# A change to a kernel

A Trainium2 kernel in raw Bass for eight cores. Each change is traced through the code before it is run; then its result is given, and at the end why.

## The inputs

From the reference program:

~~~python
D_MODEL = 1024
BATCH = 1
SEQ = 512
DEPTH = 1
DEC_BATCH = 1
DEC_SEQ = 64
PAST_LEN = 128
CHUNK = 64
D_MIX = D_MODEL
D_A = D_MIX // 2
DK_A = 128
DV_A = 128
H_A = D_A // DV_A
A_CONV = 4
D_B = D_MIX // 4
B_BLOCKS = 4
B_BW = D_B // B_BLOCKS
B_CONV = 4
RG_C = 8.0
D_C = D_MIX - D_A - D_B
H_C = 4
DK_C = D_C // H_C
DV_C = D_C // H_C
N_MEM = 256
MEM_HEADS = 4
MEM_HEAD_DIM = D_MODEL // MEM_HEADS
D_FF = 2816
FFN_CONV = 3
RMS_EPS = 1e-6
IN_SIZES = (3 * D_A, D_A, H_A, H_A, D_B, D_B, H_C * DK_C, H_C * DK_C, D_C, D_C)
N_IN = sum(IN_SIZES)
kernel_name = "hybrid_gdn_rglru_hgrn2_stream_step"
~~~

The reference program's inputs, by name, type and shape, before any split over the cores:

~~~text
x_prompt: float32 [1, 512, 1024]
x_sample: float32 [1, 64, 1024]
cache_mem_k: float32 [1, 1, 256, 4, 256]
cache_mem_v: float32 [1, 1, 256, 4, 256]
state_a_conv: float32 [1, 1, 3, 1536]
state_a_S: float32 [1, 1, 4, 128, 128]
state_b_conv: float32 [1, 1, 3, 256]
state_b_h: float32 [1, 1, 256]
state_c_S: float32 [1, 1, 4, 64, 64]
state_ffn_conv: float32 [1, 1, 2, 5632]
mem_prompt: float32 [1, 256, 1024]
norm_mix: float32 [1, 1024]
w_in: float32 [1, 1024, 3592]
a_conv_w: float32 [1, 4, 1536]
a_A_log: float32 [1, 4]
a_dt_bias: float32 [1, 4]
a_norm: float32 [1, 128]
b_conv_w: float32 [1, 4, 256]
b_conv_b: float32 [1, 256]
b_w_r: float32 [1, 4, 64, 64]
b_b_r: float32 [1, 256]
b_w_i: float32 [1, 4, 64, 64]
b_b_i: float32 [1, 256]
b_lambda: float32 [1, 256]
c_lb_logits: float32 [1, 256]
c_norm: float32 [1, 64]
w_out: float32 [1, 1024, 1024]
norm_attn: float32 [1, 1024]
norm_mem: float32 [1, 1024]
w_q: float32 [1, 1024, 1024]
w_k: float32 [1, 1024, 1024]
w_v: float32 [1, 1024, 1024]
w_o: float32 [1, 1024, 1024]
norm_ffn: float32 [1, 1024]
w_up: float32 [1, 1024, 5632]
ffn_conv_w: float32 [1, 3, 5632]
ffn_conv_b: float32 [1, 5632]
w_down: float32 [1, 2816, 1024]
norm_final: float32 [1024]
~~~

## The kernel

This version passes the check below. Parts that the changes do not touch are left out, as marked.

~~~python
from contextlib import ExitStack
import concourse.bass as bass
from concourse import mybir
F32 = mybir.dt.float32
F32R = mybir.dt.float32r
U32 = mybir.dt.uint32
ALU = mybir.AluOpType
ACT = mybir.ActivationFunctionType
AX_X = mybir.AxisListType.X
CORES = 8
P = 128
D = 1024
KC = D // P
PROMPT = 512
SAMPLE = 64
L = PROMPT
TILES = L // P
OWN = TILES - 1
O0 = OWN * P
HALO = 2
KEEP = -(-PROMPT // (CORES - 1))
KEEP += KEEP % 2
W = KEEP + HALO
# ... lines 24 to 32 stand in the diff
N0 = L - N
FROM = N0 - O0
HEADS = 4
N_MEM = 256
D_FF = 2816
NF = D_FF // P
WIDE = 512
FB = D_FF // (WIDE // 2)
EPS = 1e-6
LEVELS = 7
class Steps:
    def __init__(self, sem, rounds):
        self.sem, self.value, self.made = sem, {}, 0
        for r, names in rounds:
            for name in names:
                assert (r, name) not in self.value, (r, name)
                self.value[(r, name)] = len(self.value) + 1
    def at(self, r, name):
        return self.sem, self.value[(r, name)]
    def did(self, r, name):
        self.made += 1
        assert self.value[(r, name)] == self.made, (r, name)
        return self.sem, 1
COL = {"mix": 0, "attn": 8, "ffn": 16, "mem": 24, "a_w": 32, "b_w": 80, "b_b": 88, "b_r": 90, "b_i": 92,
# ... lines 57 to 60 left out
OUTS = [("gates", 0)] + [("b_x", i) for i in range(2)] + [("k", i) for i in range(4)] + [("v", i) for i in range(4)]
# ... lines 62 to 65 left out
G_OF = {o: g for g, o in enumerate(OUTS)}
COLS = {kind: 2 * HEADS if kind == "gates" else P if kind in NARROW else 256 if kind == "c_g" else WIDE for kind, i in OUTS}
K_OF = {kind: min(KC, D // n) for kind, n in COLS.items()}
SLOTS = [(g, j) for g, (kind, i) in enumerate(OUTS) for j in range((NF if kind == "down" else KC) // K_OF[kind])]
FIRST_SLOT, LAST_SLOT = {}, {}
for _n, (_g, _j) in enumerate(SLOTS):
    FIRST_SLOT.setdefault(_g, _n)
    LAST_SLOT[_g] = _n
W_IN_COL = {"gates": 2048, "q": 0, "k": 512, "v": 1024, "z": 1536, "b_x": 2056, "bg_cq": 2312, "c_f": 2824,
            "c_i": 3080, "c_g": 3336}
RAW, HL = 4, 3
CONV = ("b_x", "k", "v")
CONV_BANK = 3
BLOCK_OF = {"k": 4, "v": 8}
ROWS_OF = {"q": N, "bg_cq": N, "z": N, "c_g": N, "w_out": W, "w_q": W, "w_o": W, "up": W, "down": W}
LATE = ("w_out", "w_q", "w_o", "up", "down")
FIRST_LATE = FIRST_SLOT[G_OF[("w_out", 0)]]
def splits(n):
    return OUTS[SLOTS[n][0]][0] in NARROW + ("w_k", "w_v")
SPLIT = [n for n in range(len(SLOTS)) if splits(n)]
NTH = {n: q for q, n in enumerate(SPLIT)}
SPLIT_BUFFER, SPLIT_BEFORE, SPLIT_AFTER, _last_use = {}, {}, {}, {}
for _n, _q in NTH.items():
    SPLIT_BUFFER[_n] = _q % HL
# ... lines 90 to 109 stand in the diff
_turn, _last = 0, {}
for _g, (_kind, _i) in enumerate(OUTS):
    if _kind in ("w_k", "w_v"):
        BANK[_g] = 0
        _used = (0, 1)
    elif _kind in ("q", "bg_cq", "z", "c_g"):
        BANK[_g] = int(_kind in ("bg_cq", "c_g"))
        TURN_BANK[_g] = 2
        _used = (BANK[_g],)
    elif _kind in LATE:
        BANK[_g] = _turn % 2
# ... lines 121 to 124 left out
        BANK[_g] = _i if _kind in ("c_f", "c_i") else _g % 3
# ... lines 126 to 137 left out
def mixer_tasks():
# ... lines 139 to 141 left out
    def task(name, items, pe, rest, after=(), behind=()):
# ... lines 143 to 146 left out
    for half in range(2):
        last = f"K{HALF * half + HALF - 1}"
        for ph in inverse_phases():
            pe, rest = {"c": (0, 2.4), "T5": (0.5, 1.0), "Y5": (0.5, 1.2), "T6": (1.0, 1.0), "Y6": (1.0, 1.0)}.get(ph, (0.9, 1.0 if ph[0] == "T" else 1.3))
# ... lines 151 to 153 left out
        own = int(c == OWN)
# ... lines 155 to 160 left out
    for c in range(TILES):
        for ph in hg_phases(c):
            pe, rest = {"v": (0.3, 1.2), "a0": (0.9, 0.1), "kd": (0, 2.0), "kdt": (0.3, 1.2), "o": (0.5 + 0.9 * (c == OWN), 2.0)}.get(
# ... lines 164 to 179 left out
MO_ORDER = (2, 0, 3, 1)
STEP_COST = {"w_k": 1.4, "w_v": 1.4, "c_g": 0.43, "c_i": 0.7}
def schedule():
    out = [("start",)]
    def parts(kind, i=0):
        g = G_OF[(kind, i)]
        got, low = [], []
        for n in range(FIRST_SLOT[g], LAST_SLOT[g] + 1):
            for k in range(K_OF[kind]):
                got += [("part", g, n, k)] + low
                low = []
            for m in [m for m in SPLIT if SPLIT_AFTER.get(m) == n]:
                if OUTS[SLOTS[m][0]][0] in ("w_k", "w_v"):
# ... lines 193 to 198 stand in the diff
    def turned(kind, i=0):
        g = G_OF[(kind, i)]
        return [("rows", g)], [("turn", g), ("post", g)]
    def period(kind, i, within, after):
        got = posted(kind, i)
        return got[:4] + within + got[4:] + after
    def posted(kind, i):
        got = parts(kind, i)
        n = max(n for n, x in enumerate(got) if x[0] == "part") + 1
        return got[:n] + [("post", G_OF[(kind, i)])] + got[n:]
    first, got = parts("gates"), posted("b_x", 0)
# ... lines 210 to 238 left out
    while tasks:
        able = [name for name, (items, pe, rest, after, behind) in tasks.items()
                if all(ready.get(x, now + 1) <= now for x in after) and all(x in ready for x in behind)]
        if able:
            items, pe, rest, after, behind = tasks.pop(able[0])
# ... lines 244 to 254 left out
    def cut(items, *at):
        got, n = [[]], 0
        for x in items:
            if len(got) <= len(at) and n == at[len(got) - 1] and x[0] == "part":
                got.append([])
            n += x[0] == "part"
            got[-1].append(x)
        return got
# ... lines 263 to 267 left out
    turn, post = turned("w_q", 0)[1]
    out += a + [turn] + b + [post, ("att", 0, "s"), ("att", 0, "exp")] + c + [("att", 0, "norm")] + d
    out += [("att", 0, "pt")] + e + turned("w_q", 1)[0] + [("att", 0, "pv0")]
    turn, post = turned("w_q", 1)[1]
    out += [turn, post, ("att", 0, "pv1"), ("att", 1, "s"), ("att", 1, "exp")]
    a, b, c, d = cut(parts("w_o", 0), 2, 3, 4)
    out += a + [("att", 1, "norm")] + b + [("att", 1, "pt")] + c + [("att", 1, "pv0"), ("att", 1, "pv1")] + d + [("res", 2, 0)]
    a, b = cut(parts("w_o", 1), 2)
# ... lines 276 to 286 stand in the diff
    assert len(set(parts_of)) == len(parts_of) and sorted(parts_of, key=lambda x: x[1:3]) == sorted(parts_of)
    assert [x[1] for x in out if x[0] == "w" and x[2] == x[3] - 1] == SPLIT
    return out
LN_SCALE = -2.4260151319598084
def build(nc, x, cache_mem_k, cache_mem_v, state_a_conv, state_a_S, c_state, x_own, mem_prompt, mem_cols, b_w_diag, params,
# ... lines 292 to 294 left out
    with ctx:
        def sb(name, shape, dt=F32, into=ctx):
            return into.enter_context(nc.sbuf_tensor("t_" + name, shape, dt))
        def sem(name):
            return ctx.enter_context(nc.semaphore(name))
        x_pk = sb("x_pk", [P, 2, PACK])
        raw = sb("raw", [P, RAW, KC * P])
        ident = sb("ident", [P, P])
        ones = sb("ones", [P, P])
        half_ones = sb("half_ones", [P, P])
        upto_m = sb("upto_m", [P, P])
        lev = sb("lev", [P, LEVELS, P])
# ... lines 307 to 318 stand in the diff
        NS = sb("NS", [P, L])
        SQ = sb("SQ", [P, 2, L])
# ... lines 321 to 340 left out
        ckT = sb("ckT", [P, 2, L], into=mix_ctx)
# ... lines 342 to 352 left out
        hK = sb("hK", [P, 2, P], into=mix_ctx)
# ... lines 354 to 357 left out
        hQ, att = (xbT[:, i, :].rearrange("p (a b i) -> p a b i", a=2, b=2) for i in range(2))
# ... lines 359 to 366 left out
        late_ctx = ExitStack()
# ... lines 368 to 375 left out
        rows_f = sb("rows_f", [P, 2, PACK], into=late_ctx)
        f_tail = sb("f_tail", [P, FB, 4, HALO], into=late_ctx)
        last_raw = sb("last_raw", [P, LAST_RAW, KC * P], into=late_ctx)
# ... lines 379 to 385 stand in the diff
        pg = [ctx.enter_context(nc.psum_tensor(f"pg{i}", [P, 2, 512], F32)) for i in range(2)]
        pm = ctx.enter_context(nc.psum_tensor("pm", [P, 4, 512], F32))
        A, B, C, DD = (pm[:, i, :] for i in range(4))
# ... lines 389 to 395 left out
        def bank(b):
            return pg[b // 2][:, b % 2, :]
# ... lines 398 to 401 left out
        def hg_bank(l):
            return pg[1][:, 1, :] if l % 2 else DD
# ... lines 404 to 412 left out
        def q32(b):
            return slice(32 * b, 32 * b + 32)
# ... lines 415 to 420 left out
        def over(m, h):
            return m.unsqueeze(1).to_broadcast([m.shape[0], h, m.shape[1]])
# ... lines 423 to 428 left out
        def operand(kind, kk):
            if kind in LATE:
                return {"w_out": mixT, "w_o": qT, "down": F}.get(kind, xw)[:, kk, :]
# ... lines 432 to 439 stand in the diff
            i = BUFFER[n]
            return raw[:, i, :] if i < RAW else more_raw[:, i - RAW, :] if i < RAW + MORE_RAW else last_raw[:, i - RAW - MORE_RAW, :]
# ... lines 442 to 461 left out
        def by_k(ap, kind):
            return ap[:, 0:K_OF[kind] * COLS[kind]].rearrange("p (k n) -> p k n", k=K_OF[kind])
# ... lines 464 to 479 left out
        slot_done = sem("slot_done")
# ... lines 481 to 488 left out
        for kind in ("k", "v", "b_x"):
# ... lines 490 to 492 left out
        for kind in ("gates", "w_q", "bg_cq", "z", "c_g"):
            after_dve[kind] = ["evac"]
        for kind in ("w_k", "w_v"):
# ... lines 496 to 511 left out
        final_pool = Steps(sem("final_pool"), [(0, ["w"])])
# ... lines 513 to 528 left out
        def own(c, names):
            return names if c == OWN else []
# ... lines 531 to 557 left out
        hg_pe = Steps(sem("hg_pe"), [(c, ["v"] + own(c, [f"A{l}" for l in range(LEVELS + 1)]) + ["kd"] + own(c, ["o"]) + ["S"]
                                      + own(c, ["ss"])) for c in range(TILES)])
        hg_dve = Steps(sem("hg_dve"), [(c, own(c, ["q0", "dk1", "dq1"] + [
            x for l in range(1, LEVELS + 1) for x in [f"qa{l}", f"qb{l}", f"att{l - 1}"] + (
                [f"dk{l + 1}", f"dq{l + 1}"] if l < LEVELS else [f"att{l}"])]) + [
# ... lines 563 to 569 stand in the diff
        mem_act = Steps(sem("mem_act"), [(0, ["sq0", "sq1", "ln", "exp"])] + [(1 + k, ["col"]) for k in range(KC)])
        mems_act = Steps(sem("mems_act"), [(x, ["hi"]) for x in range(4)])
# ... lines 572 to 574 left out
        at_pe = Steps(sem("at_pe"), [(h, ["s", "t", "pv0", "pv1"]) for h in range(2)])
        at_dve = Steps(sem("at_dve"), [(h, ["max", "nmax", "rec", "norm", "o0", "o1"]) for h in range(2)])
# ... lines 577 to 583 stand in the diff
                for c in (2 * n, 2 * n + 1) if n < 2 else ():
                    sp.dma_start(x_nat[:, c, :], x[c * P:(c + 1) * P, :]).then_inc(x_loaded[c], 16)
# ... lines 586 to 589 left out
                if n == 5:
                    sp.dma_start(keepT[:], keep).then_inc(keep_loaded, 16)
                    sp.dma_start(keep_col[:], keep_rows).then_inc(keep_loaded, 16)
                    sp.dma_start(keep_win[:], keep_own).then_inc(keep_loaded, 16)
                    sp.dma_start(nat[:], mem_prompt.rearrange("(c p) d -> p c d", p=P)).then_inc(mem_loaded, 16)
                    sp.dma_start(memT[:], mem_cols).then_inc(mem_loaded, 16)
                if n == 7:
                    sp.dma_start(x_pk[:], x_own).then_inc(own_loaded, 16)
# ... lines 598 to 600 left out
                if n in (9, 10):
                    to, src, loaded = ((Kn, cache_mem_k, keys_loaded), (Vn, cache_mem_v, values_loaded))[n - 9]
# ... lines 603 to 623 left out
        def _(pe):
            def mm(out, lhsT, rhs, start=True, stop=True, within=False):
                return pe.matmul(out, lhsT, rhs, start=start, stop=stop, skip_group_check=within)
            def part(g, n, k):
# ... lines 628 to 667 left out
                elif kind in ("w_k", "w_v"):
                    if begins and kind == "w_k" and i == 0:
                        pe.wait_ge(*mems_pool.at(3, "lo"))
                    for t in range(2):
                        if begins and g > G_WK:
                            pe.wait_ge(*post_dve.at(PREV[g], f"evac{t}"))
                        mh, ml = (m[:, kk, t * P:(t + 1) * P] for m in (MH, ML))
                        mm(bank(t), mh, wh, begins, False)
                        mm(bank(t), mh, wl, False, False)
# ... lines 677 to 689 stand in the diff
                if kind in turned_kinds:
                    return rows_act.at(g, "rows")
# ... lines 692 to 696 left out
            def turn(g):
                kind, i = OUTS[g]
                pe.wait_ge(*rows_act.at(g, "rows"))
                if kind == "q":
                    pe.wait_ge(own_loaded, 16 * 2)
                    pe.wait_ge(const_ready, CONSTS)
                if kind == "bg_cq":
                    pe.wait_ge(*tap_dve.at(0, "tap3"))
                if kind == "z":
                    pe.wait_ge(*post_dve.at(G_OF[("bg_cq", 0)], "evac"))
                if kind == "up" and i >= 2:
                    pe.wait_ge(*post_dve.at(g - 2, "val2"))
# ... lines 709 to 716 stand in the diff
                    c = slice(j * P, (j + 1) * P)
                    if kind == "q":
                        q = mm(to[:, j * P:j * P + N], rows_q[0:N + PRE, c], turn_q[0:N + PRE, :])
# ... lines 720 to 722 left out
                    else:
                        q = pe.transpose(to[:, j * P:j * P + N], rows_m[0:N, c], ident[0:N, 0:N])
                q.then_inc(*turn_pe.did(g, "t"))
            def xt(s, b):
# ... lines 727 to 741 stand in the diff
                    pe.wait_ge(const_ready, EARLY_CONSTS)
                pe.wait_ge(x_loaded[c], 16)
# ... lines 744 to 748 left out
            def gate_rows(part):
                if part == 0:
# ... lines 751 to 753 left out
                    q.then_inc(*gate_pe.did(0, "turn"))
# ... lines 755 to 847 left out
            def gdn(c, p, ph):
# ... lines 849 to 884 left out
                elif ph == "o":
# ... lines 886 to 893 left out
                    each(lo, lambda h: T(KD_TMP[c % 2])[:, h, :], lambda h: T(7)[:, h, :]).then_inc(*did(c, "S"))
                elif ph == "ss":
                    pe.wait_ge(*dve.at(c, "S"))
                    pe.wait_ge(*act_.at(c, "osq"))
                    mm(lo, ones[:], T(8)).then_inc(*did(c, "ss"))
            def hg(c, ph):
# ... lines 900 to 902 left out
                if ph == "v":
                    pe.wait_ge(*post_act.at(G_OF[("c_i", 1)], "evac"))
# ... lines 905 to 908 left out
                    for i in range(2):
                        q = pe.transpose(d2[:, i, :], cvT[:, i, tile], ident[:])
# ... lines 911 to 917 stand in the diff
                    if l > 1:
                        pe.wait_ge(*hg_dve.at(c, f"att{l - 2}"))
# ... lines 920 to 926 stand in the diff
                    pe.wait_ge(*(hg_dve.at(c, f"att{LEVELS}") if c == OWN else hg_act.at(c, "v1")))
                    for i in range(2):
                        q = pe.transpose(d2[:, i, :], hK[:, i, :], ident[:])
                    q.then_inc(*hg_pe.did(c, "kd"))
                elif ph == "o":
                    pe.wait_ge(*hg_act.at(c, "kdt"))
                    if c == OWN:
                        pe.wait_ge(*hg_pool.at(c, "qe"))
# ... lines 935 to 939 left out
                        q.then_inc(*hg_pe.did(c, "o"))
# ... lines 941 to 948 left out
            def mix_out():
# ... lines 950 to 953 left out
            def kt(j):
# ... lines 955 to 966 left out
            def attention(h, ph):
# ... lines 968 to 983 left out
                elif ph in ("pv0", "pv1"):
# ... lines 985 to 988 left out
                    for d in range(2):
                        j = 4 * h + 2 * x + d
                        for t in range(2):
# ... lines 992 to 998 stand in the diff
        @block.vector
        def _(v):
# ... lines 1001 to 1004 left out
            def pasts():
                v.wait_ge(par_loaded, 16)
                for x, n, at in (("a", 12, 0), ("b", 2, 12)):
                    st = col(x + "_st", 0, PRE * n).rearrange("p (t n) -> p t n", t=PRE)
                    out, term = (past[:, i, :, at:at + n] for i in range(2))
                    for j in range(PRE):
                        w = over(col(x + "_w", j * n, n), PRE - j)
                        if j:
                            v.tensor_tensor(term[:, 0:PRE - j], st[:, j:PRE], w, ALU.mult).then_inc(*past_dve.did(x, f"m{j}"))
                            settle(past_dve)
                            v.tensor_tensor(out[:, 0:PRE - j], out[:, 0:PRE - j], term[:, 0:PRE - j], ALU.add).then_inc(*past_dve.did(x, f"j{j}"))
# ... lines 1016 to 1018 left out
            def x_(c):
# ... lines 1020 to 1027 left out
            def post(g):
# ... lines 1029 to 1035 left out
                if kind in ("w_k", "w_v"):
                    v.wait_ge(*mem_act.at(0, "exp"))
                    v.wait_ge(*((keys_loaded if kind == "w_k" else values_loaded), 16))
                    to, m = (Kn if kind == "w_k" else Vn), slice(i * WIDE, (i + 1) * WIDE)
# ... lines 1040 to 1074 left out
            def turned(g, kind, i):
                v.wait_ge(*turn_pe.at(g, "t"))
                pre = heads(turn_bank(g))
                if kind == "w_q":
                    if i == 0:
                        v.wait_ge(*mo_act.at(0, "st"))
                    v.tensor_copy(qT[:, 4 * i:4 * i + 4, :], by_rows(turn_bank(g))).then_inc(*post_dve.did(g, "evac"))
                elif kind == "bg_cq":
                    v.wait_ge(const_ready, CONSTS)
                    v.tensor_copy(cqT[:, :, FROM:P], pre[:, 2:4, 0:N])
                    v.tensor_copy(gateT[:], pre[:, 0:2, 0:N]).then_inc(*post_dve.did(g, "evac"))
                elif kind in ("z", "c_g"):
                    at, to = (0, zT) if kind == "z" else (HEADS * N, cgT)
                    if kind == "z":
                        v.wait_ge(*rgy_dve.at(0, "y"))
                    v.wait_ge(*turn_pe.at(G_OF[("c_g", 0)], "t"))
                    v.tensor_copy(to[:], turn_bank(g)[:, at:at + to.shape[1] * N].rearrange("p (h i) -> p h i", i=N)).then_inc(*post_dve.did(g, "evac"))
                else:
                    pre = by_rows(turn_bank(g))
                    at = slice(INJ - W0 - HALO, INJ - W0)
                    st = col("f_st", 8 * i, 8).rearrange("p (q t) -> p q t", q=4)
                    v.tensor_tensor(pre[:, :, at], pre[:, :, at], st, ALU.add).then_inc(*post_dve.did(g, "state"))
                    v.tensor_copy(f_tail[:, i], pre[:, :, W - HALO:W]).then_inc(*post_dve.did(g, "tail"))
                    settle(post_dve)
                    for half, acc in ((0, ug), (1, uv)):
                        for j in range(3):
                            if j:
                                settle(post_dve)
                            for b in range(2):
                                ch = half * NF + 2 * i + b
                                o, x_ = acc[:, i % 2, b, :], pre[:, 2 * half + b, j:j + KEEP]
                                c = (COL["f_w"], COL["f_w"] + 44, COL["f_w2"])[j] + ch
                                w = par[:, c:c + 1]
                                if j:
                                    q = v.scalar_tensor_tensor(o, x_, w, o, ALU.mult, ALU.add)
                                else:
                                    q = v.tensor_scalar(o, x_, w, col("f_b", ch), ALU.mult, ALU.add)
                            q.then_inc(*post_dve.did(g, ("gate", "val")[half] + str(j)))
                    v.wait_ge(*post_act.at(g, "silu"))
                    settle(post_dve)
                    v.tensor_tensor(F[:, 2 * i:2 * i + 2, HALO:W], ug[:, i % 2], uv[:, i % 2], ALU.mult).then_inc(*post_dve.did(g, "prod"))
            def tap(g, j):
# ... lines 1117 to 1120 left out
                for b in range(4):
                    o, x_, w = qT4[:, b, WIN:P], pre[:, b, N - W - PRE + j:N - PRE + j], par[:, COL["a_w"] + 12 * j + b:COL["a_w"] + 12 * j + b + 1]
# ... lines 1123 to 1130 left out
            def xt(s, b):
# ... lines 1132 to 1134 left out
                else:
                    v.wait_ge(slot_done, LAST_SLOT[G_WQ + 1] + 1)
# ... lines 1137 to 1139 left out
            def rstd(s):
# ... lines 1141 to 1144 left out
                if s == 2:
                    v.wait_ge(*rstd_dve.at(s, "rec"))
                    v.tensor_tensor(r, r, keep_win[:], ALU.mult).then_inc(*rstd_dve.did(s, "keep"))
# ... lines 1148 to 1156 stand in the diff
            def by_tile(ap):
                return ap.rearrange("p (c h) -> p c h", h=4)
            def gate_rows(part):
                if part == 0:
                    v.wait_ge(*gate_pe.at(0, "turn"))
# ... lines 1162 to 1165 left out
                    v.tensor_tensor(of_tile, both[:, :, 1, :], of_tile, ALU.add).then_inc(*gate_dve.did(0, "rows"))
# ... lines 1167 to 1189 left out
                    v.tensor_tensor(gv_(6), gv_(5), gv_(2), ALU.subtract).then_inc(*gate_dve.did(0, "kd"))
# ... lines 1191 to 1246 left out
                v.tensor_copy(h_own[:, i, :], rg_tmp(i)[:, N0:L]).then_inc(*rg_dve.did(3 + i, "own"))
# ... lines 1248 to 1342 left out
                def did(r, name):
                    return gdn_dve[p].did(r, name)
# ... lines 1345 to 1351 left out
                    v.tensor_tensor(T(KD_TMP[c % 2]), half_of(C, 0), cols(gv[:, 6, g2], P), ALU.mult).then_inc(*did(f"R{c}", "kd"))
# ... lines 1353 to 1385 left out
                def parts(ap, s):
                    return ap.rearrange("p i (b h r) -> p i b h r", h=2, r=s)
# ... lines 1388 to 1476 left out
        def _(act):
            def f(out, in_, fn, **kw):
                return act.activation(out, in_, fn, **kw)
# ... lines 1480 to 1499 left out
            def split(k):
                act.wait_ge(*feed_pe.at(0, f"x{k}"))
                act.wait_ge(mix_loaded, 16)
                f(XH[:, k, :], x_bank(k), ACT.Identity, scale=col("mix", k)).then_inc(*feed_act.did(0, f"hi{k}"))
            def x_(c):
                act.wait_ge(x_loaded[c], 16)
                r = rstd_tok[:, c:c + 1]
                f(tmp[:, 2 * c:2 * c + 2, :].rearrange("p a b -> p (a b)"), x_nat[:, c, :], ACT.Square, accum_out=r).then_inc(*norm_act.did(c, "sq"))
                act.wait_ge(*norm_act.at(c, "sq"))
                f(r, r, ACT.Sqrt, bias=EPS, scale=1.0 / D).then_inc(*norm_act.did(c, "sqrt"))
            def rows(g):
                kind, i = OUTS[g]
                act.wait_ge(slot_done, LAST_SLOT[g] + 1)
                if kind in LATE:
                    s = 1 if kind == "w_q" else 2
# ... lines 1515 to 1523 stand in the diff
                if kind in ("z", "c_g"):
                    act.wait_ge(*turn_pe.at(G_OF[("bg_cq" if kind == "z" else "z", 0)], "t"))
                to = rows_q if kind == "q" else rows_m
                f(to[0:nt, 0:COLS[kind]], bank(BANK[g])[0:nt, 0:COLS[kind]], ACT.Copy).then_inc(*rows_act.did(g, "rows"))
                if kind == "q":
                    act.wait_ge(*rows_act.at(g, "rows"))
                    act.dma_start(a_conv_out[:, 0:WIDE], rows_q[N - PRE:N, :]).then_inc(stored, 16)
            def post(g):
                kind, i = OUTS[g]
                if kind in CONV:
                    act.wait_ge(slot_done, LAST_SLOT[g] + 1)
# ... lines 1535 to 1538 left out
                    f(tails[:, at:at + 2 * step + 1:step], bank(BANK[g])[:, L - PRE:L], ACT.Copy).then_inc(*post_act.did(g, "tail"))
# ... lines 1540 to 1547 left out
                if kind in ("bg_cq", "z", "c_g"):
# ... lines 1549 to 1552 left out
                    else:
                        to = zT if kind == "z" else cgT
                        f(to[:], to[:], ACT.Silu).then_inc(*post_act.did(g, "silu"))
                if kind == "up":
                    act.wait_ge(*post_dve.at(g, "gate2"))
                    f(ug[:, i % 2], ug[:, i % 2], ACT.Silu).then_inc(*post_act.did(g, "silu"))
            def res(s, b):
# ... lines 1560 to 1573 stand in the diff
                    return
                f(r, total, ACT.Ln, bias=EPS, scale=1.0 / D).then_inc(*rstd_act.did(s, "ln"))
                act.wait_ge(*rstd_act.at(s, "ln"))
                f(r, r, ACT.Exp, scale=-0.5).then_inc(*rstd_act.did(s, "exp"))
# ... lines 1578 to 1586 stand in the diff
            def exps():
                act.wait_ge(par_loaded, 16)
                f(small[:, 44:48], col("row8", 0, 4), ACT.Exp).then_inc(*gate_act.did(0, "eA"))
                act.wait_ge(*rg_dve.at(0, "abs"))
                f(small[:, 50:52], small[:, 50:52], ACT.Exp, scale=-1.0).then_inc(*rg_act.did(0, "exp"))
                act.wait_ge(*hgp_dve.at(0, "e0"))
                f(small[:, 56:58], small[:, 56:58], ACT.Exp).then_inc(*hgp_act.did(0, "e"))
            def silu(g):
                kind, i = OUTS[g]
                act.wait_ge(*post_dve.at(g, "tap3"))
                to = kvT[:, BLOCK_OF[kind] - 4 + i, :]
                f(to, to, ACT.Silu).then_inc(*silu_act.did(g, "silu"))
            def gate_rows(part):
                if part == 0:
                    act.wait_ge(*gate_dve.at(0, "neg"))
                    f(gv_(4), gv_(4), ACT.Exp, scale=-1.0).then_inc(*gate_act.did(0, "exp"))
# ... lines 1603 to 1814 left out
        def _(pool):
            made = [0]
            def link(ins):
                ins.then_inc(const_ready, 1)
                made[0] += 1
                pool.wait_ge(const_ready, made[0])
# ... lines 1821 to 1864 left out
            def levels():
                link(pool.memset(lev[:], 0.0))
                for l in range(LEVELS):
# ... lines 1868 to 1871 left out
                    link(select(w, ALU.is_ge, 0.0, 0, [[-2 * s, nb], [0, s]], 1))
                    link(select(w, ALU.is_ge, 0.0, s - 1, [[2 * s, nb], [0, s]], -1))
# ... lines 1874 to 1879 stand in the diff
                if part == 2:
                    pool.wait_ge(keep_loaded, 16 * 3)
# ... lines 1882 to 1887 left out
            def own():
                pool.wait_ge(*feed_dve.at(0, f"lo{KC - 1}"))
                pool.tensor_tensor(XO[:], XH[:, :, N0:L].bitcast(F32), XL[:, :, N0:L].bitcast(F32), ALU.add).then_inc(*own_pool.did(0, "own"))
            def post(g):
                kind, i = OUTS[g]
                if kind in ("w_k", "w_v") and i == 1:
                    pool.wait_ge(*post_dve.at(g, "evac1"))
                    to, src = ((mem_k_out, Kn) if kind == "w_k" else (mem_v_out, Vn))
# ... lines 1896 to 1905 left out
            def late():
# ... lines 1907 to 1915 left out
            def inv(half, ph):
# ... lines 1917 to 1924 left out
                elif ph[0] == "T" and int(ph[1:]) + 1 < SMALL:
                    l = int(ph[1:])
                    if l > 1:
                        pool.wait_ge(*inv_pe[half].at(0, f"T{l - 1}"))
# ... lines 1929 to 1934 left out
            def hg(c, ph):
                tile = slice(c * P, (c + 1) * P)
                D_ = lambda name: hg_pool.did(c, name)
# ... lines 1938 to 1945 stand in the diff
                    def first(ap):
                        return ap.rearrange("p i (b h r) -> p i b h r", h=2, r=s)[:, :, :, 0, :]
                    pool.wait_ge(*hg_act.at(c, f"E{l}"))
                    pool.wait_ge(*hg_pe.at(c, f"A{l - 1}"))
                    pool.tensor_tensor(first(hK[:]), first(ckT[:, :, tile]), first(hE[:]), ALU.mult).then_inc(*D_(f"k{l}"))
                elif ph == "kd":
                    pool.wait_ge(*hg_act.at(c, "ek1"))
                    if c == OWN:
                        pool.wait_ge(*hg_pe.at(c, f"A{LEVELS}"))
                    pool.tensor_tensor(hK[:], ckT[:, :, tile], hE[:], ALU.mult).then_inc(*D_("kd"))
                elif ph == "kdt" and c == OWN:
                    pool.wait_ge(*hg_act.at(c, "eq"))
                    pool.tensor_tensor(hE[:], cqT[:], hE[:], ALU.mult).then_inc(*D_("qe"))
# ... lines 1959 to 1965 stand in the diff
                if what in handlers:
                    handlers[what](*args)
_STATES = ['cache_mem_k', 'cache_mem_v', 'state_a_conv', 'state_a_S', 'state_b_conv', 'state_b_h', 'state_c_S', 'state_ffn_conv']
_FLAT = {'cache_mem_k': (N_MEM, D), 'cache_mem_v': (N_MEM, D), 'mem_prompt': (N_MEM, D), 'state_a_S': (HEADS, P, P),
# ... lines 1970 to 1972 left out
_OUTS = [(P, 2 * PACK), (N_MEM, D), (N_MEM, D), (3, 1536), (HEADS, P, P), (3, 256), (256,), (HEADS, 64, 64), (P, FB * 4 * HALO)]
# ... lines 1974 to 1979 left out
def _ffn_packed(np, rows):
    return rows.reshape(HALO, 2, FB, 2, P).transpose(2, 1, 3, 0, 4)
# ... lines 1982 to 1992 stand in the diff
                    ("a_w", given["a_conv_w"]), ("b_w", given["b_conv_w"]), ("b_b", given["b_conv_b"]), ("b_r", given["b_b_r"]),
                    ("b_i", given["b_b_i"]), ("lam", given["b_lambda"]), ("lb", given["c_lb_logits"]), ("b_h", given["state_b_h"]),
# ... lines 1995 to 2002 left out
def _packed(np, given):
    out = np.zeros((len(SLOTS), P, KC * P), np.float32)
    for n, (g, j) in enumerate(SLOTS):
        kind, i = OUTS[g]
        nk, nc_ = K_OF[kind], COLS[kind]
        k0 = MO_ORDER[j] * nk if kind == "w_out" else j * nk
        w = given["w_in" if kind in W_IN_COL else {"up": "w_up", "down": "w_down"}.get(kind, kind)][0]
        rows = w[k0 * P:(k0 + nk) * P]
        if kind == "up":
            half = nc_ // 2
            rows = np.concatenate([rows[:, i * half:(i + 1) * half], rows[:, D_FF + i * half:D_FF + (i + 1) * half]], axis=1)
        else:
            c0 = W_IN_COL.get(kind, 0) + i * nc_
            rows = rows[:, c0:c0 + nc_]
        out[n, :, 0:nk * nc_] = rows.reshape(nk, P, nc_).transpose(1, 0, 2).reshape(P, nk * nc_)
    return out
def kernel(**inputs):
# ... lines 2020 to 2023 left out
    given = {k: _np.ascontiguousarray(v) for k, v in inputs.items()}
    given = {k: v.reshape(_FLAT.get(k, v.shape)) for k, v in given.items()}
# ... lines 2026 to 2029 left out
    for c in range(CORES):
# ... lines 2031 to 2034 left out
        keep = _np.concatenate([_np.zeros(L - n, xp.dtype), _np.ones(n, xp.dtype)])
        own = dict(given)
# ... lines 2037 to 2043 left out
        own["b_w_diag"] = _np.stack([_diag(_np, own["b_w_r"][0]), _diag(_np, own["b_w_i"][0])], axis=1)
        own["c_state"] = _diag(_np, own["state_c_S"])
# ... lines 2046 to 2056 stand in the diff
    for name, a in cores[0].items():
        args.append(nc.dram_tensor(name, a.shape, _mybir.dt.from_np(a.dtype), kind="ExternalInput").ap())
    for i, shape in enumerate(_OUTS):
        args.append(nc.dram_tensor(f"out_{i}_dram", shape, _mybir.dt.float32, kind="ExternalOutput").ap())
    build(nc, *args)
    r = _run(nc, cores, core_ids=list(range(CORES)))
    got = [[res[f"out_{i}_dram"] for i in range(len(_OUTS))] for res in r.results]
    for g in got:
        g[0], g[8] = _unpacked_rows(_np, g[0])[HALO:W], _ffn_rows(_np, g[8])
    rows = [got[c][0][max(0, KEEP - last[c]):] for c in range(sample_core)]
# ... lines 2067 to 2072 left out
~~~

## The check

Each version is built for the chip and then run in the instruction-level simulator with its race detector on. The run must end, and the outputs must be finite and agree with the reference within bounds. A version can fail by a data race, a semaphore race, a deadlock, NaN or inf, wrong values, a read of memory that it has not written, or a refusal by the build. The simulator fills memory that was never written with NaN and refuses most reads of bytes that still belong to an earlier tile. The race detector takes semaphore waits and drains, with what follows from them, as order. Queue order serves between TensorE's matmuls and transposes, except in the row-tile case below; on another engine it does not order a compute instruction's write after an earlier compute instruction's read, whatever the distance. It also counts as data races, when nothing orders them, two engines on one PSUM bank and 32-partition quadrant, reads included; two matmuls from different row tiles of one tiling mode into one bank and quadrant; and two Pool instructions in which different Q7 cores both read or both write the same 16 partitions, the cores being counted from each operand's start partition. A wait on an engine's compute instruction covers its earlier compute instructions. Most reads of SBUF or PSUM bytes last written under another tensor's name are refused, padding included.

## Change 1, to the kernel above

~~~diff
--- before.py
+++ after.py
@@ -24,9 +24,9 @@
 W0 = L - W
 WIN = W0 - O0
 B32 = P // 32
-ROW_BLOCKS = -(-W // 32)
-WP = 32 * ROW_BLOCKS
-PACK = ROW_BLOCKS * P
+TOP, REST = 64, 32
+WP = TOP + REST
+PACK_A, PACK = 2 * P, 3 * P
 INJ = L - SAMPLE
 PRE = 3
 N = W + PRE + 1
@@ -90,20 +90,20 @@
     SPLIT_BEFORE[_n] = _last_use.get(SPLIT_BUFFER[_n])
     _last_use[SPLIT_BUFFER[_n]] = _n
     if _q >= HL:
-        SPLIT_AFTER[_n] = max([SPLIT_BEFORE[_n]] * (SPLIT_BEFORE[_n] is not None) + [_n - RAW])
-OVER_XL, OVER_W, LAST_RAW = 4, 2 * HL, 14
+        SPLIT_AFTER[_n] = max([SPLIT_BEFORE[_n]] * (SPLIT_BEFORE[_n] is not None) + [_n - (RAW if _n < FIRST_SLOT[G_OF[("w_k", 0)]] else HL)])
+OVER_XL, OVER_W, LAST_RAW = 4, 2 * HL, 13
 MORE_RAW = OVER_XL + OVER_W
+FIRST_MEM = FIRST_SLOT[G_OF[("w_k", 0)]]
+assert (FIRST_LATE - FIRST_MEM) % (RAW + OVER_XL) == 0
 BUFFER, USED_BEFORE, _last_use = {}, {}, {}
 for _n in range(len(SLOTS)):
-    _r = (_n - FIRST_LATE) % (RAW + MORE_RAW + LAST_RAW)
-    if _n < FIRST_LATE:
+    _m = (_n - FIRST_MEM) % (RAW + OVER_XL) if _n < FIRST_LATE else (_n - FIRST_LATE) % (RAW + MORE_RAW + LAST_RAW)
+    if _n < FIRST_MEM:
         BUFFER[_n] = _n % RAW
-    elif _r < OVER_XL:
-        BUFFER[_n] = RAW + _r
-    elif _r < OVER_XL + RAW:
-        BUFFER[_n] = (FIRST_LATE + _r) % RAW
+    elif _m < OVER_XL:
+        BUFFER[_n] = RAW + _m
     else:
-        BUFFER[_n] = _r
+        BUFFER[_n] = (FIRST_MEM + _m) % RAW if _m < OVER_XL + RAW else _m
     USED_BEFORE[_n] = _last_use.get(BUFFER[_n])
     _last_use[BUFFER[_n]] = _n
 BANK, TURN_BANK, PREV = {}, {}, {}
@@ -193,6 +193,8 @@
                     low += [(x, m, piece, 2) for piece in range(2) for x in ("w", "low")]
                 else:
                     got += [("w", m, 0, 1), ("low", m, 0, 1)]
+            if kind in LATE and ((n - FIRST_SLOT[g]) % 4 == 3 or n == LAST_SLOT[g]):
+                got.append(("rest", g, n - (n - FIRST_SLOT[g]) % 4, n))
         return got + low
     def narrow(kind, i):
         return posted(kind, i) if kind in NARROW else parts(kind, i) + [("post", G_OF[(kind, i)])]
@@ -276,11 +278,13 @@
     out += a + [("xt", 2, 0)] + b + [("res", 2, 1)]
     late = [("xt", 2, 1), ("rstd", 2)]
     for i in range(FB):
-        a, b = cut(parts("up", i), 3)
-        out += a + late + b + turned("up", i)[0]
+        got = parts("up", i)
+        n = -1 if i else 3
+        out += got[:n] + late + got[n:] + turned("up", i)[0]
         late = turned("up", i)[1]
-    a, b, c = cut(parts("down", 0), 3, 6)
-    out += a + late[:1] + b + late[1:] + c
+    got = parts("down", 0)
+    n = [x[0] for x in got].index("rest")
+    out += got[:n] + late + got[n:]
     a, b, c = cut(parts("down", 1), 4, NF - 4)
     out += a + [("res", 3, 0)] + b + [("last",)] + c + [("res", 3, 1), ("rstd", 3), ("finish",)]
     parts_of = [x for x in out if x[0] == "part"]
@@ -307,12 +311,13 @@
         lev32 = sb("lev32", [P, SMALL, 32])
         ident32 = sb("ident32", [P, 32])
         same32 = sb("same32", [P, P])
+        same64 = sb("same64", [P, P])
         turn_q = sb("turn_q", [P, N])
-        rstd_col = sb("rstd_col", [P, 4, ROW_BLOCKS])
-        ssq = sb("ssq", [P, 4, 2, ROW_BLOCKS])
+        rstd_col = sb("rstd_col", [P, 4, 2])
+        ssq = sb("ssq", [P, 4, 2, 2])
         warm = sb("warm", [P, 1])
         rstd_tok = sb("rstd_tok", [P, TILES])
-        keep_win = sb("keep_win", [P, ROW_BLOCKS])
+        keep_win = sb("keep_win", [P, 2])
         par = sb("par", [P, PARS])
         keepT = sb("keepT", [P, L])
         keep_col = sb("keep_col", [P, TILES])
@@ -379,7 +384,7 @@
         rows_a = sb("rows_a", [P, 2, PACK], into=late_ctx)
         ug = sb("ug", [P, 2, 2, KEEP], into=late_ctx)
         uv = sb("uv", [P, 2, 2, KEEP], into=late_ctx)
-        w_final = sb("w_final", [P, 2, P], into=late_ctx)
+        w_final = sb("w_final", [P, 2, PACK], into=late_ctx)
         yrow = sb("yrow", [P, 2, PACK], into=late_ctx)
         st_rows = sb("st_rows", [P, P], into=late_ctx)
         late_ctx.close()
@@ -432,8 +437,11 @@
             return XO[:, kk, :]
         def packed(ap):
             return ap.rearrange("p (r c) -> p r c", c=P)
+        PART = (slice(0, PACK_A), slice(PACK_A, PACK))
         def by_rows(ap):
             return ap[:, 0:4 * WP].rearrange("p (q t) -> p q t", t=WP)
+        def turned_to(ap, r):
+            return by_rows(ap)[:, r::2, 0:TOP] if r < 2 else by_rows(ap)[:, :, TOP:WP]
         def turn_bank(g):
             return bank(TURN_BANK[g])
         def buffer(n):
@@ -563,7 +571,7 @@
             "S00", "S10", "S01", "S11"] + before_own(c, ["in"]) + own(c, ["on"])) for c in range(TILES)])
         hg_act = Steps(sem("hg_act"), [(c, ["v0", "v1"] + own(c, [f"E{l}" for l in range(1, LEVELS + 1)]) + ["ek0", "ek1"]
                                         + own(c, ["eq"]) + ["eb", "kdt"] + own(c, ["o", "osq", "ln", "exp"])) for c in range(TILES)])
-        hg_pool = Steps(sem("hg_pool"), [(c, own(c, ["k0"] + [f"k{l}" for l in range(1, LEVELS + 1)]) + ["kd"] + own(c, ["qe"]))
+        hg_pool = Steps(sem("hg_pool"), [(c, own(c, [f"k{l}" for l in range(1, LEVELS + 1)]) + ["kd"] + own(c, ["qe"]))
                                          for c in range(TILES)])
         mo_pe = Steps(sem("mo_pe"), [(0, ["st"])])
         mo_act = Steps(sem("mo_act"), [(0, ["st"])])
@@ -577,7 +585,7 @@
         at_act = Steps(sem("at_act"), [(h, ["exp0", "exp1", "pt"]) for h in range(2)])
         block = ctx.enter_context(nc.Block())
         STATES, ALL_STORES = 4, 1 + 5 + 1 + 2
-        EARLY_CONSTS, ZEROS, CONSTS, STATE_READY, LATE_READY = 7, 12, 49, 16 * 2, 16
+        EARLY_CONSTS, ZEROS, CONSTS, STATE_READY, LATE_READY = 7, 12, 51, 16 * 2, 16
         @block.sync
         def _(sp):
             for n in range(len(SLOTS)):
@@ -677,13 +685,22 @@
                         q = mm(bank(t), ml, wh, False, ends)
                 elif kind in LATE:
                     x_, w = operand(kind, kk), by_k(buffer(n), kind)[:, k, :]
-                    for r in range(ROW_BLOCKS):
-                        for j in range(4):
-                            o = bank(BANK[g])[q32(j), P * r:P * r + P]
-                            q = mm(o, x_[:, q32(r)], w[:, P * j:P * j + P], begins and r == 0, ends, within=r > 0)
+                    for h in range(2):
+                        mm(bank(BANK[g])[TOP * h:TOP * h + TOP, 0:PACK_A], x_[:, 0:TOP], w[:, PACK_A * h:PACK_A * h + PACK_A], begins, ends)
+                    return
                 else:
                     q = mm(bank(BANK[g])[0:ROWS_OF[kind], 0:COLS[kind]], operand(kind, kk), by_k(buffer(n), kind)[:, k, :], begins, ends)
                 if k == K_OF[kind] - 1:
+                    q.then_inc(slot_done, 1)
+            def rest(g, n0, n1):
+                kind, i = OUTS[g]
+                for n in range(n0, n1 + 1):
+                    for k in range(K_OF[kind]):
+                        kk = K_OF[kind] * (MO_ORDER[n - FIRST_SLOT[g]] if kind == "w_out" else n - FIRST_SLOT[g]) + k
+                        x_, w = operand(kind, kk), by_k(buffer(n), kind)[:, k, :]
+                        for j in range(B32):
+                            q = mm(bank(BANK[g])[q32(j), PART[1]], x_[:, TOP:WP], w[:, P * j:P * j + P], False,
+                                   n == LAST_SLOT[g] and k == K_OF[kind] - 1, within=True)
                     q.then_inc(slot_done, 1)
             def freed(g, b):
                 kind, i = OUTS[g]
@@ -709,8 +726,8 @@
                 to = turn_bank(g)
                 if kind in LATE:
                     rows = packed((rows_a if kind == "w_q" else rows_f)[:, i % 2, :])
-                    for r in range(ROW_BLOCKS):
-                        q = pe.transpose(by_rows(to)[:, :, q32(r)], rows[:, r, :], ident[:])
+                    for r in range(3):
+                        q = pe.transpose(turned_to(to, r), rows[:, r, :], ident[:])
                     q.then_inc(*turn_pe.did(g, "t"))
                     return
                 for j in range(COLS[kind] // P):
@@ -727,15 +744,16 @@
                 pe.wait_ge(*res_dve.at(s, f"add{b}"))
                 if s == 1 and b == 0:
                     pe.wait_ge(*mo_act.at(0, "st"))
-                for r in range(ROW_BLOCKS):
-                    q = pe.transpose(by_rows(pm[:, b, :])[:, :, q32(r)], packed(x_pk[:, b, :])[:, r, :], ident[:])
+                for r in range(3):
+                    q = pe.transpose(turned_to(pm[:, b, :], r), packed(x_pk[:, b, :])[:, r, :], ident[:])
                 q.then_inc(*xt_pe.did(s, f"t{b}"))
             def rstd(s):
                 if s < 3:
                     pe.wait_ge(*xt_dve.at(s, "xw1"))
                 pe.wait_ge(*res_act.at(s, "sq1"))
-                for b in range(2):
-                    q = mm(pm[:, 1, PACK:PACK + ROW_BLOCKS], same32[:], ssq[:, s, b, :], b == 0, b == 1)
+                for x, same in enumerate((same64, same32)):
+                    for b in range(2):
+                        q = mm(pm[:, 1, PACK + x:PACK + x + 1], same[:], ssq[:, s, b, x:x + 1], b == 0, b == 1)
                 q.then_inc(*rstd_pe.did(s, "sum"))
             def x_(c):
                 if c == 0:
@@ -911,7 +929,8 @@
                     q.then_inc(*hg_pe.did(c, "v"))
                 elif ph[0] == "a":
                     l = int(ph[1:])
-                    pe.wait_ge(*hg_pool.at(c, f"k{l}"))
+                    if l:
+                        pe.wait_ge(*hg_pool.at(c, f"k{l}"))
                     pe.wait_ge(*hg_dve.at(c, f"qb{l}" if l else "q0"))
                     if l == 1:
                         pe.wait_ge(*inv_dve[1].at(0, "y6"))
@@ -920,7 +939,7 @@
                     elif l == 0:
                         pe.wait_ge(*hg_act.at(c, "v1"))
                     for i in range(2):
-                        q = mm(hg_bank(l).rearrange("p (a b i) -> p a b i", a=2, b=2)[:, i, :, :], hK[:, i, :], hQ[:, i, :, :])
+                        q = mm(hg_bank(l).rearrange("p (a b i) -> p a b i", a=2, b=2)[:, i, :, :], hK[:, i, :] if l else ckT[:, i, tile], hQ[:, i, :, :])
                     q.then_inc(*hg_pe.did(c, f"A{l}"))
                 elif ph == "kdt":
                     pe.wait_ge(*hg_pool.at(c, "kd"))
@@ -992,7 +1011,7 @@
                             q = mm((DD, C)[x][:, d * P:d * P + W], Vn[:, t, j * P:(j + 1) * P], PT[:, 2 * x + t, :], t == 0, t == 1)
                     q.then_inc(*at_pe.did(h, ph))
             handlers = {"x": x_, "part": part, "gate_rows": gate_rows, "l2": l2, "rg": rg, "gda": gda, "inv": inv, "gdn": gdn,
-                        "hg": hg, "mix_out": mix_out, "kt": kt, "att": attention, "turn": turn, "xt": xt, "rstd": rstd}
+                        "hg": hg, "mix_out": mix_out, "kt": kt, "att": attention, "turn": turn, "xt": xt, "rstd": rstd, "rest": rest}
             for what, *args in SCHED:
                 if what in handlers:
                     handlers[what](*args)
@@ -1148,9 +1167,9 @@
             def finish():
                 v.wait_ge(*rstd_dve.at(3, "rec"))
                 v.wait_ge(late_loaded, LATE_READY)
-                for r in range(ROW_BLOCKS):
-                    q = v.scalar_tensor_tensor(packed(yrow[:, 1, :])[:, r, :], packed(x_pk[:, 1, :])[:, r, :], rstd_col[:, 3, r:r + 1],
-                                               w_final[:, 1, :], ALU.mult, ALU.mult)
+                for x in range(2):
+                    y, of, w = (ap[:, 1, PART[x]] for ap in (yrow, x_pk, w_final))
+                    q = v.scalar_tensor_tensor(y, of, rstd_col[:, 3, x:x + 1], w, ALU.mult, ALU.mult)
                 q.then_inc(*rstd_dve.did(3, "y1"))
             def gv_(r):
                 return gv[:, r, :]
@@ -1515,9 +1534,9 @@
                     act.wait_ge(*(rstd_act.at(1, "exp") if s == 1 else rstd_dve.at(2, "keep")))
                     if kind == "up" and i >= 2:
                         act.wait_ge(*turn_pe.at(g - 2, "t"))
-                    to, of = (packed(ap) for ap in ((rows_a if kind == "w_q" else rows_f)[:, i % 2, :], bank(BANK[g])[:, 0:PACK]))
-                    for r in range(ROW_BLOCKS):
-                        q = f(to[:, r, :], of[:, r, :], ACT.Identity, scale=rstd_col[:, s, r:r + 1])
+                    to, of = (rows_a if kind == "w_q" else rows_f)[:, i % 2, :], bank(BANK[g])
+                    for x in range(2):
+                        q = f(to[:, PART[x]], of[:, PART[x]], ACT.Identity, scale=rstd_col[:, s, x:x + 1])
                     q.then_inc(*rows_act.did(g, "rows"))
                     return
                 nt = ROWS_OF[kind]
@@ -1560,14 +1579,14 @@
                 act.wait_ge(*res_dve.at(s, f"add{b}"))
                 if s == 1:
                     act.wait_ge(*mo_act.at(0, "st"))
-                for r in range(ROW_BLOCKS):
-                    q = f(packed(yrow[:, b, :])[:, r, :], packed(x_pk[:, b, :])[:, r, :], ACT.Square, accum_out=ssq[:, s, b, r:r + 1])
+                for x in range(2):
+                    q = f(yrow[:, b, PART[x]], x_pk[:, b, PART[x]], ACT.Square, accum_out=ssq[:, s, b, x:x + 1])
                 q.then_inc(*res_act.did(s, f"sq{b}"))
             def last():
                 act.wait_ge(*res_act.at(3, "sq0"))
                 f(warm[:], ssq[:, 3, 0, 0:1], ACT.Sqrt)
             def rstd(s):
-                r, total = rstd_col[:, s, :], pm[:, 1, PACK:PACK + ROW_BLOCKS]
+                r, total = rstd_col[:, s, :], pm[:, 1, PACK:PACK + 2]
                 act.wait_ge(*rstd_pe.at(s, "sum"))
                 if s > 1:
                     f(r, total, ACT.Sqrt, bias=EPS, scale=1.0 / D).then_inc(*rstd_act.did(s, "sqrt"))
@@ -1578,9 +1597,9 @@
             def finish():
                 act.wait_ge(*rstd_dve.at(3, "rec"))
                 act.wait_ge(*final_pool.at(0, "w"))
-                for r in range(ROW_BLOCKS):
-                    y = packed(yrow[:, 0, :])[:, r, :]
-                    q = f(y, y, ACT.Identity, scale=rstd_col[:, 3, r:r + 1])
+                for x in range(2):
+                    y = yrow[:, 0, PART[x]]
+                    q = f(y, y, ACT.Identity, scale=rstd_col[:, 3, x:x + 1])
                 q.then_inc(*rstd_act.did(3, "y0"))
             def gv_(r):
                 return gv[:, r, :]
@@ -1874,6 +1893,8 @@
                 for b in range(B32):
                     link(pool.tensor_scalar(lev32[q32(b)], lev[q32(b), 0:SMALL, q32(b)], 1.0, None, ALU.mult))
                     link(pool.tensor_scalar(ident32[q32(b)], ident[q32(b), q32(b)], 1.0, None, ALU.mult))
+                for h in range(2):
+                    link(pool.tensor_tensor(same64[:, TOP * h:TOP * h + TOP], ident[:, 0:TOP], ident[:, TOP:P], ALU.add))
                 link(pool.tensor_scalar(heads(same32[:]), over(ident32[:], B32), 1.0, None, ALU.mult))
                 assert made[0] == CONSTS, made[0]
             def rg(part):
@@ -1938,8 +1959,6 @@
                 if ph == "v" and c == OWN:
                     pool.wait_ge(*l2_pe.at(3, "ss"))
                     pool.memset(mixT[:, :, W:WP], 0.0).then_inc(*mix_pool.did(0, "pad"))
-                    pool.wait_ge(*hg_pe.at(c - 1, "S"))
-                    pool.tensor_scalar(hK[:], ckT[:, :, tile], 1.0, 1.0, ALU.mult, ALU.mult).then_inc(*D_("k0"))
                 elif ph[0] == "b":
                     l = int(ph[1:])
                     s = 1 << (l - 1)
@@ -1959,7 +1978,7 @@
             def last():
                 pool.wait_ge(*res_act.at(3, "sq0"))
                 pool.wait_ge(late_loaded, LATE_READY)
-                pool.tensor_tensor(packed(yrow[:, 0, :]), packed(x_pk[:, 0, :]), over(w_final[:, 0, :], ROW_BLOCKS), ALU.mult).then_inc(*final_pool.did(0, "w"))
+                pool.tensor_tensor(yrow[:, 0, :], x_pk[:, 0, :], w_final[:, 0, :], ALU.mult).then_inc(*final_pool.did(0, "w"))
             handlers = {"last": last, "start": start, "consts": consts, "post": post,
                         "store_states": store_states, "own": own, "rg": rg, "gda": gda, "inv": inv, "gdn": gdn, "hg": hg, "low": split_low, "mem_split": mem_split, "late": late}
             for what, *args in SCHED:
@@ -1982,11 +2001,16 @@
 def _ffn_rows(np, cols):
     return cols.reshape(P, FB, 2, 2, HALO).transpose(4, 2, 1, 3, 0).reshape(HALO, 2 * D_FF)
 def _packed_rows(np, rows):
-    out = np.zeros((WP, rows.shape[1]), np.float32)
-    out[0:rows.shape[0]] = rows
-    return out.reshape(ROW_BLOCKS, 32, 2, B32, P).transpose(3, 1, 2, 0, 4).reshape(P, 2, PACK)
+    x = np.zeros((WP, rows.shape[1]), np.float32)
+    x[0:rows.shape[0]] = rows
+    top = x[0:TOP].reshape(TOP, 2, 2, PACK_A).transpose(2, 0, 1, 3).reshape(P, 2, PACK_A)
+    rest = x[TOP:].reshape(REST, 2, B32, P).transpose(2, 0, 1, 3).reshape(P, 2, P)
+    return np.concatenate([top, rest], axis=2)
 def _unpacked_rows(np, packed):
-    return packed.reshape(B32, 32, 2, ROW_BLOCKS, P).transpose(3, 1, 2, 0, 4).reshape(WP, D)
+    x = packed.reshape(P, 2, PACK)
+    top = x[:, :, 0:PACK_A].reshape(2, TOP, 2, PACK_A).transpose(1, 2, 0, 3).reshape(TOP, D)
+    rest = x[:, :, PACK_A:].reshape(B32, REST, 2, P).transpose(1, 2, 0, 3).reshape(REST, D)
+    return np.concatenate([top, rest])
 def _params(np, given):
     out = np.zeros((P, PARS), np.float32)
     for name, v in (("mix", given["norm_mix"]), ("attn", given["norm_attn"]), ("ffn", given["norm_ffn"]), ("mem", given["norm_mem"]),
@@ -2046,11 +2070,10 @@
         own["params"] = _params(_np, own)
         own["weights"] = weights
         own["x_own"] = _packed_rows(_np, own["x"][W0:])
-        final = _packed_rows(_np, _np.broadcast_to(given["norm_final"], (W, D)))
-        own["final_rows"] = final[:, :, 0:P]
+        own["final_rows"] = _packed_rows(_np, _np.broadcast_to(given["norm_final"], (W, D)))
         own["keep"] = _np.broadcast_to(keep, (P, L))
         own["keep_rows"] = keep.reshape(TILES, P).T
-        own["keep_own"] = _np.tile(_np.pad(keep[W0:], (0, WP - W)).reshape(ROW_BLOCKS, 32).T, (B32, 1))
+        own["keep_own"] = _packed_rows(_np, _np.broadcast_to(keep[W0:, None], (W, D)))[:, 0, 0:PACK:PACK_A]
         cores.append({f"in_{k}_dram": _np.ascontiguousarray(own[k]) for k in _ORDER})
     nc = _bacc.Bacc("TRN2", target_bir_lowering=False, num_devices=CORES)
     args = []
~~~

### Trace

1. Hunks in order.
 - Row packing constants: TOP=64, REST=32, WP=96, PACK_A=256, PACK=384.
 - Ring: SPLIT_AFTER, LAST_RAW 14→13, BUFFER from FIRST_MEM.
 - Schedule: new `("rest", g, n0, n1)` items; `up` and `down` reordered.
 - SBUF: `same64` added; `rstd_col`, `ssq`, `keep_win` narrowed; `w_final` widened.
 - Helpers `PART` and `turned_to`; `hg_pool` loses k0; CONSTS 49→51.
 - PE: late matmuls, `rest` with `slot_done`, transposes, rstd sums, `hg` a0.
 - DVE and ACT: row scaling, squares and finish in two pieces.
 - Pool: same64 built, k0 copy gone, `last` widened.
 - Host: packing, unpacking, `final_rows`, `keep_own`.

2. Sizes. KEEP = ceil(512/7) = 74, W = 76, N = 80. The old code had ROW_BLOCKS = 3, WP = 96 and PACK = 384, so the last two keep their values. In the late space, `w_final` grows by 512 floats (2048 B) and `last_raw` shrinks by 4096 B. Outside it `same64` adds 512 B, against 52 B saved in the small tensors. The full total cannot be formed.

3. Late matmuls. `bank(BANK[g])[TOP * h:TOP * h + TOP, 0:PACK_A]` gets 64 output partitions at 0 and 64, 256 columns. `rest` writes `q32(j)` at columns 256:384, with start False. Does the first rest add to old data? The Trainium skill's PSUM page says `first_mm` clears bits for the whole bank on the quadrants written. h=0 clears quadrants 0 and 1, h=1 clears 2 and 3, and only columns 0:256 are then set. The first rest (n0, k=0) finds clear bits and overwrites; every later step adds. For `up`, 8 top steps are followed by 8 rest steps. For `down`, 11 slots give rests 0..3, 4..7 and 8..10, since 10 - 2 = 8. No rest repeats `start`, so no partial sum is lost. All contractions use K=128, hence one row tile, and 384 columns fit a bank.

4. `slot_done`. Top returns before the increment; rest increments once per slot, in slot order. `rows` waits for `LAST_SLOT[g] + 1`, and each rest precedes `rows` or `res`: `cut` opens a new list only at a part, so a trailing rest stays in its last piece. Could a weight load starve? The late ring is 4 + 10 + 13 = 27 buffers and a rest lags by at most 4 slots, so a load waits for a slot whose rest does not need that load. Buffer reuse waits now cover the rest reads.

5. Operand order in rest. For w_out, `2 * MO_ORDER[n - first] + k` gives 4,5,0,1,6,7,2,3, the order `_packed` stores. All the tops have passed their waits by then. `xt` on DVE waits for the last w_q count before it may replace xw, and that count now follows rest.

6. Schedule of `up`. For i=0, `got[:3]` is three parts, then xt and rstd, as before. For i>=1, `got[:-1]` is 8 parts, then turn and post of i-1, then rest, then rows. Cycle? PE turn(i-1) waits for rows(i-1), whose slots are complete. ACT silu(i-1) waits for DVE gate2, which waits for that turn. ACT rows(i) then waits for rest(i), behind the turn. All arrows go backwards. `down` 0 puts turn and post of up 10 after 8 parts; kk 20 and 21 come with slot 10, later. No cycle.

7. Ring from FIRST_MEM. m=0..3 use buffers 4..7, m=4..7 use raw; FIRST_MEM+4 lands on FIRST_MEM % 4, last used by FIRST_MEM-4. Two w_k and two w_v outputs of 4 slots make 16, satisfying the assertion if they sit directly before w_out; the OUTS lines are left out. Are buffers 4..7, laid over XL, free that early? The sync lines holding the specific wait are left out. What the printed lines offer: the preceding load, FIRST_MEM-1, waits for slot FIRST_MEM-5, and if q, bg_cq, z and c_g (14 slots) sit just before, that slot reads XO, which exists only after Pool's read of XL. PE's narrow reads would be earlier too. This closes only conditionally. In the late ring index 8..26 maps to more_raw through 13 and last_raw 14..26, 13 buffers.

8. Split timing. For w_k slots the bound becomes n-3. With HL=3 and consecutive splits, SPLIT_BEFORE is n-3 as well, so only the first ones move. Order is asserted against SPLIT.

9. Turning. Top rows[:, r, :] holds feature 256h + 128r + c at partition 64h + t. The transpose yields columns (h,t); `by_rows(ap)[:, r::2, 0:TOP]` takes q = r, r+2, that is 2h+r, shape 2×64. r=2 gives 4×32 at `TOP:WP`. The three writes tile all 384 columns, with operand counts 128 each.

10. rstd. `same64[:, 64h+m]` = ident[:, m] + ident[:, 64+m], so row k is 1 where k ≡ m mod 64: the two partitions holding row m. Two links, 49+2=51. x=0 writes column 384, x=1 column 385; the second start clears bits only, and data at 384 stays. ACT reads both after `sum`. Every ssq piece is written by an accumulate before use. PE waited for CONSTS at the q turn.

11. Host. Top reshapes (64,2,2,256) to (h,row,b,c), rest (32,2,4,128) to (j,row,b,c); the unpacking reverses both. `keep_own` takes columns 0 and 256 of block 0, one from each part, shape [128,2]. Padding is zero.

12. k0 removed. A0 now reads `ckT[:, i, tile]`, the same values. The writer of ckT is not printed; PE waits for DVE q0, and an earlier Pool kd, which reads ckT, is already waited for by PE kdt. k1 writes only first halves of hK: who wrote the second halves? kd of tile 2, under that name, so they are finite and written. Do they leak into A1? The level mask keeps partitions 2sb..2sb+s-1, first-half keys; stale ones are masked, and odd keys were meaningless at level 1 before as well. WAR: k1 waits for A0, and PE's hK transposes for tile 2 come before it, so the lost wait on S is covered. Every printed wait names k1 or later.

13. The two pieces of each ACT or DVE step write disjoint column ranges; Pool's product is SBUF only, DVE's scalar is `[P,1]`. Waits on rec, w and late_loaded stand. Late tensors behind last_raw move; not all of their freeing waits are printed.

14. Weighing. No certain fault appears. The riskiest new access is the w_k load into the XL overlay, closed in part by the slot_done wait of the preceding load; next is the stale half of hK, closed by the level masks. The forecast is a pass, with the remaining doubt mostly a race over the overlay.

Verdict before the run: it passes the check (chance of passing: 77 in 100).

### Result

The version passed the check. It also gave the right result on a Trainium2 chip.

## Why change 1 passed

A near version deadlocked:

~~~text
DeadlockException: Deadlock detected!
simulate(): machine quiescent with 22 timeline(s) still parked — deadlock:
  Core 0: PE waits for DVE, DVE waits for PE.
  Core 0: PE is stuck at I-2538 (Matmult, kernel.py:633): xt_dve (Sem164) is 3 and must be >= 4. DVE I-4283 (TensorTensor, kernel.py:1156) would add 1, but comes 1 instruction after I-4282, where DVE is stuck.
  Core 0: DVE is stuck at I-4282 (EventSemaphore, just before kernel.py:1156): xt_pe (Sem163) is 3 and must be >= 4. PE I-2553 (Matmult, kernel.py:747) would add 1, but comes 11 instructions after I-2538, where PE is stuck.
[cut]
~~~

From that version to this one:

~~~diff
--- before.py
+++ after.py
@@ -280,5 +280,6 @@
     for i in range(FB):
         got = parts("up", i)
-        out += got[:-1] + late + got[-1:] + turned("up", i)[0]
+        n = -1 if i else 3
+        out += got[:n] + late + got[n:] + turned("up", i)[0]
         late = turned("up", i)[1]
     got = parts("down", 0)
~~~

The fragile place is the first `up` output. Its rows are scaled by the rstd that `late = [("xt", 2, 1), ("rstd", 2)]` leads to, and its matmuls read `operand(kind, kk)`, which is `xw` for `up`. With K_OF = 2, each of its 4 slots gives two part items: parts 0 to 3 (slots 0 and 1) use kk 0 to 3, and parts 4 to 7 use kk 4 to 7, the half of `xw` that `xt` on DVE fills for b=1.

DVE writes that half only after PE's transposes raise `xt_pe`. So the PE item `("xt", 2, 1)` must stand before the first part that needs them. `n = -1 if i else 3` puts it after three parts for i=0. For i>=1, `late` is only the turn and post of the previous `up`, and it may wait until all eight parts are out.

The near version used `got[:-1]` for every i. The run shows the result: PE is stuck at I-2538, a Matmult, needing `xt_dve` 4 with 3 present. DVE needs `xt_pe` 4. PE I-2553, a Matmult whose count would supply it, comes 11 instructions after the stuck one. One in-order queue holds both the wait and the instruction that would satisfy it. That rule follows from the code and the message. The exact PE wait line is not printed.

The trace in hindsight. The forecast was right. Step 6 decided it: it ran `got[:3]` for i=0 and `got[:-1]` for i>=1 and found no cycle. It noted "as before" for i=0 without saying that later parts need `xt` b=1, so the reason for 3 stayed unnamed.



Step 7 rested on left-out sync waits and a guessed order of outputs before w_k; the pass settles that doubt for the simulator, and no race or overwritten-tile read was reported. Step 12 rested on the unprinted writer of ckT and on level masks whose `att` lines are left out; step 13 on unprinted freeing waits. The pass settles these for the simulator.

To carry over. When parts of a matmul group are moved relative to the PE item that feeds another engine's write of their operand, check the first loop trip separately: that item must stand on PE's queue before the first part that waits for the write.
